# Scratch-slot accounting in the list scheduler, drain sums without a scratch tile, and matmuls onto pre-filled PSUM banks

A Trainium2 kernel in Tile, reviewed for correctness before it was run.

## The reference

~~~python
import math
import jax, jax.numpy as jnp
from jax import lax
import numpy as np
D_MODEL = 2048
BATCH = 1
SEQ = 256
DEPTH = 2
MIX_WIDTH = D_MODEL
GLA_HEADS = 8
GLA_DV = (MIX_WIDTH // 2) // GLA_HEADS
GLA_DK = GLA_DV // 2
GLA_GATE_RANK = 16
GLA_GATE_TAU = 16.0
GLA_CHUNK = 64
SB_HEADS = 8
SB_DH = (MIX_WIDTH // 2) // SB_HEADS
SB_BLOCK = 128
D_FF = 4 * D_MODEL
EPS = 1e-6
COL_SIZES = (
    GLA_HEADS * GLA_DK,
    GLA_HEADS * GLA_DK,
    GLA_HEADS * GLA_DV,
    GLA_HEADS * GLA_DV,
    GLA_GATE_RANK,
    SB_HEADS * SB_DH,
    SB_HEADS * SB_DH,
    SB_HEADS * SB_DH,
)
D_IN = sum(COL_SIZES)
COL_SPLITS = tuple(int(v) for v in np.cumsum(COL_SIZES)[:-1])
kernel_name = "hybrid_gla_stickbreaking_parallel_heads"
def rms_norm(x, g):
    xf = x.astype(jnp.float32)
    y = xf * lax.rsqrt(jnp.mean(xf * xf, axis=-1, keepdims=True) + EPS)
    return (y * g.astype(jnp.float32)).astype(x.dtype)
def split_heads(t, n_heads):
    b, s, _ = t.shape
    return t.reshape(b, s, n_heads, -1).transpose(0, 2, 1, 3)
def gla_chunked(q, k, v, log_a):
    b_, h_, t_, dk = q.shape
    dv = v.shape[-1]
    n = t_ // GLA_CHUNK
    f32 = jnp.float32
    q = q.astype(f32).reshape(b_, h_, n, GLA_CHUNK, dk) * (dk ** -0.5)
    k = k.astype(f32).reshape(b_, h_, n, GLA_CHUNK, dk)
    v = v.astype(f32).reshape(b_, h_, n, GLA_CHUNK, dv)
    g = log_a.astype(f32).reshape(b_, h_, n, GLA_CHUNK, dk)
    bcum = jnp.cumsum(g, axis=3)
    b_last = bcum[:, :, :, -1:, :]
    q_e = q * jnp.exp(bcum)
    k_e = k * jnp.exp(-bcum)
    causal = jnp.tril(jnp.ones((GLA_CHUNK, GLA_CHUNK), dtype=bool))
    scores = jnp.einsum('bhncd,bhnsd->bhncs', q_e, k_e)
    scores = jnp.where(causal, scores, 0.0)
    o_intra = jnp.einsum('bhncs,bhnse->bhnce', scores, v)
    k_dec = k * jnp.exp(b_last - bcum)
    u = jnp.einsum('bhncd,bhnce->bhnde', k_dec, v)
    decay = jnp.exp(b_last[:, :, :, 0, :])
    def step(state, inp):
        d, uu = inp
        return d[..., None] * state + uu, state
    s0 = jnp.zeros((b_, h_, dk, dv), f32)
    _, s_prev = lax.scan(step, s0, (jnp.moveaxis(decay, 2, 0), jnp.moveaxis(u, 2, 0)))
    s_prev = jnp.moveaxis(s_prev, 0, 2)
    o_inter = jnp.einsum('bhncd,bhnde->bhnce', q_e, s_prev)
    return (o_intra + o_inter).reshape(b_, h_, t_, dv)
def stick_breaking_attention(q, k, v):
    b_, h_, t_, d = q.shape
    n_blocks = t_ // SB_BLOCK
    qf = q.astype(jnp.float32)
    kf = k.astype(jnp.float32)
    vf = v.astype(jnp.float32)
    scale = 1.0 / math.sqrt(d)
    key_pos = jnp.arange(t_)
    def one_block(i):
        start = i * SB_BLOCK
        qb = lax.dynamic_slice_in_dim(qf, start, SB_BLOCK, axis=2)
        z = jnp.einsum('bhqd,bhkd->bhqk', qb, kf) * scale
        q_pos = start + jnp.arange(SB_BLOCK)
        mask = key_pos[None, :] < q_pos[:, None]
        log_beta = jax.nn.log_sigmoid(z)
        log_1m = jnp.where(mask, jax.nn.log_sigmoid(-z), 0.0)
        suffix = lax.cumsum(log_1m, axis=3, reverse=True) - log_1m
        a = jnp.where(mask, jnp.exp(log_beta + suffix), 0.0)
        return jnp.einsum('bhqk,bhkd->bhqd', a, vf)
    out = lax.map(one_block, jnp.arange(n_blocks))
    return jnp.moveaxis(out, 0, 2).reshape(b_, h_, t_, d)
def hybrid_layer(x, attn_norm, w_in, w_gate_up, b_gate, gla_out_norm,
                 sb_q_norm, sb_k_norm, sb_out_norm, w_o, mlp_norm, w_up, w_down):
    b_, s_, _ = x.shape
    h = rms_norm(x, attn_norm)
    proj = jnp.einsum('bsd,de->bse', h, w_in)
    g_q, g_k, g_v, g_gate, g_lr, s_q, s_k, s_v = jnp.split(proj, COL_SPLITS, axis=-1)
    gate_logits = jnp.einsum('bsr,re->bse', g_lr, w_gate_up) + b_gate
    log_a = jax.nn.log_sigmoid(gate_logits.astype(jnp.float32)) / GLA_GATE_TAU
    o_gla = gla_chunked(split_heads(g_q, GLA_HEADS), split_heads(g_k, GLA_HEADS),
                        split_heads(g_v, GLA_HEADS), split_heads(log_a, GLA_HEADS))
    o_gla = rms_norm(o_gla.transpose(0, 2, 1, 3), gla_out_norm).astype(x.dtype)
    o_gla = o_gla * jax.nn.silu(g_gate.reshape(b_, s_, GLA_HEADS, GLA_DV))
    o_gla = o_gla.reshape(b_, s_, GLA_HEADS * GLA_DV)
    sq = rms_norm(split_heads(s_q, SB_HEADS), sb_q_norm)
    sk = rms_norm(split_heads(s_k, SB_HEADS), sb_k_norm)
    o_sb = stick_breaking_attention(sq, sk, split_heads(s_v, SB_HEADS))
    o_sb = rms_norm(o_sb.transpose(0, 2, 1, 3), sb_out_norm).astype(x.dtype)
    o_sb = o_sb.reshape(b_, s_, SB_HEADS * SB_DH)
    mixed = jnp.concatenate([o_gla, o_sb], axis=-1)
    x = x + jnp.einsum('bse,ed->bsd', mixed, w_o)
    hm = rms_norm(x, mlp_norm)
    up = jnp.square(jax.nn.relu(jnp.einsum('bsd,df->bsf', hm, w_up)))
    return x + jnp.einsum('bsf,fd->bsd', up, w_down)
def setup_inputs(seed: int = 0) -> dict:
    key = jax.random.key(seed)
    ks = jax.random.split(key, 16)
    f32 = jnp.float32
    nrm = lambda k, shape, s: jax.random.normal(k, shape, f32) * s
    gain = lambda k, shape: 1.0 + 0.02 * jax.random.normal(k, shape, f32)
    return {
        "x": jax.random.normal(ks[0], (BATCH, SEQ, D_MODEL), f32),
        "attn_norm": gain(ks[1], (DEPTH, D_MODEL)),
        "w_in": nrm(ks[2], (DEPTH, D_MODEL, D_IN), D_MODEL ** -0.5),
        "w_gate_up": nrm(ks[3], (DEPTH, GLA_GATE_RANK, GLA_HEADS * GLA_DK), GLA_GATE_RANK ** -0.5),
        "b_gate": nrm(ks[4], (DEPTH, GLA_HEADS * GLA_DK), 0.1),
        "gla_out_norm": gain(ks[5], (DEPTH, GLA_DV)),
        "sb_q_norm": gain(ks[6], (DEPTH, SB_DH)),
        "sb_k_norm": gain(ks[7], (DEPTH, SB_DH)),
        "sb_out_norm": gain(ks[8], (DEPTH, SB_DH)),
        "w_o": nrm(ks[9], (DEPTH, MIX_WIDTH, D_MODEL), MIX_WIDTH ** -0.5),
        "mlp_norm": gain(ks[10], (DEPTH, D_MODEL)),
        "w_up": nrm(ks[11], (DEPTH, D_MODEL, D_FF), D_MODEL ** -0.5),
        "w_down": nrm(ks[12], (DEPTH, D_FF, D_MODEL), D_FF ** -0.5),
    }
def reference(x, attn_norm, w_in, w_gate_up, b_gate, gla_out_norm, sb_q_norm,
              sb_k_norm, sb_out_norm, w_o, mlp_norm, w_up, w_down):
    for l in range(DEPTH):
        x = hybrid_layer(x, attn_norm[l], w_in[l], w_gate_up[l], b_gate[l], gla_out_norm[l],
                         sb_q_norm[l], sb_k_norm[l], sb_out_norm[l], w_o[l],
                         mlp_norm[l], w_up[l], w_down[l])
    return x
_drawn_inputs = setup_inputs
def setup_inputs(seed=0):
    import zlib
    import numpy as np
    out = dict(_drawn_inputs(seed))
    spreads = {}
    factors = {'b_gate': 2.973,
     'gla_out_norm': 6.064,
     'sb_q_norm': 7.746,
     'sb_k_norm': 8.0,
     'sb_out_norm': 3.82}
    for name, (base, spread) in spreads.items():
        noise = np.random.default_rng([zlib.crc32(name.encode()), seed]).standard_normal(out[name].shape)
        drawn = base * np.exp(spread * noise) if base else spread * noise
        out[name] = __import__('jax').numpy.asarray(drawn.astype(out[name].dtype))
    for name, factor in factors.items():
        out[name] = (out[name] * factor).astype(out[name].dtype)
    return out
~~~

## The kernel before

This version deadlocked:

~~~text
DeadlockException: Deadlock detected!
Tile raw_1018_4806 (needed by I-4807, InstDMACopy from kernel.py::805) is waiting for a slot of tag 'raw' of pool 'weights' (bufs=3); all of that tag's slots are held by raw_952_4501, raw_980_4634, raw_984_4658.
Tile t2_1012_4782 (needed by I-4783, InstTensorTensor from kernel.py::348) is waiting for a slot of tag 't2' of pool 'temps' (bufs=5); all of that tag's slots are held by t2_1002_4747, t2_1004_4754, t2_1006_4766, t2_1010_4776, t2_997_4731.
Tile raw2_1033_4873 (needed by I-4874, InstDMACopy from kernel.py::805) is waiting for a slot of tag 'raw2' of pool 'mlp_603' (bufs=2); all of that tag's slots are held by raw2_1025_4833, raw2_973_4606.
If the tiles on a line above must be live at the same time, raise bufs= for their tag or give some of them another tag.
  line 1438, in kernel: nc = build({n: (arrays[f"in_{n}_dram"].shape, arrays[f"in_{n}_dram"].dtype) for n in _INS})
  line 1431, in build: with tile.TileContext(nc) as tc:
~~~

Parts that the change does not touch are left out, as marked.

~~~python
import heapq
import math
from contextlib import ExitStack, nullcontext
import concourse.bass as bass
import concourse.tile as tile
from concourse import mybir
from concourse._compat import with_exitstack
from concourse.masks import make_identity
F32 = mybir.dt.float32
F32R = mybir.dt.float32r
BF16 = mybir.dt.bfloat16
AF = mybir.ActivationFunctionType
ALU = mybir.AluOpType
AX = mybir.AxisListType
P = 128
EPS = 1e-6
WARM0, WARM1 = 8, 13
T2 = 5
STEPS = [0, 0, 1, 1, 1, 2, 3, 1, 3, 2, 3, 3, 4, 4, 5, 5, 6, 5, 5, 6, 6, 6, 7, 7]
LOADS = [0, 1, 2, 3, 4, 5, 6, 7]
FAST = (1, 3, 5, 6)
FEWER = [0, 0, 1, 1, 1, 2, 3, 1, 3, 2, 3, 3, 4, 4, 5, 5, 6, 6, 6, 6, 7, 7], (1, 3, 6)
ADDED = (2, 7)
BIG = ("up", "down", "iv", "ik", "iq")
DEPTH = 2
D = 2048
T = 256
NT = T // P
KT = D // P
DFF = 4 * D
H = 8
DK = 64
DV = 128
CHUNK = 64
RANK = 16
GATE_TAU = 16.0
NEG = -1e30
C_GQ, C_GK, C_GV, C_GG = 0, 512, 1024, 2048
C_LR = 3072
C_SQ, C_SK, C_SV = 3088, 4112, 5136
AHEAD = {"iv": C_SV, "ik": C_SK, "iq": C_GQ}
class Plan:
    GAP = 0.06
    class Piece:
        def __init__(self, engine, length, fn, deps, lag):
            self.engine, self.length, self.fn, self.lag = engine, length, fn, lag
            self.deps = deps
            self.users = []
            self.after = []
    def __init__(self):
        self.pieces = []
    def add(self, engine, length, fn, *deps, lag=0.0):
        flat = []
        for d in deps:
            flat.extend(d if isinstance(d, (list, tuple)) else [d])
        self.pieces.append(Plan.Piece(engine, length, fn, [d for d in flat if d], lag))
        return self.pieces[-1]
    def run(self):
        for p in self.pieces:
            p.deps = p.deps + p.after
            for d in p.deps:
                d.users.append(p)
        t = 0.0
        for p in self.pieces:
            if p.engine == "PE":
                p.due = t
                t += p.length
        wait = {p: len(p.deps) for p in self.pieces}
        topo = [p for p in self.pieces if not p.deps]
        for p in topo:
            for u in p.users:
                wait[u] -= 1
                if not wait[u]:
                    topo.append(u)
        assert len(topo) == len(self.pieces)
        for p in reversed(topo):
            if p.engine != "PE":
                p.due = min([u.due for u in p.users], default=t) - p.length - p.lag - self.GAP
        line = {e: [p for p in self.pieces if p.engine == e] for e in ("PE", "SP", "POOL")}
        free = dict.fromkeys(("PE", "SP", "POOL", "DVE", "ACT"), 0.0)
        left = {p: len(p.deps) for p in self.pieces}
        at = dict.fromkeys(self.pieces, 0.0)
        ready = {"DVE": [], "ACT": []}
        order, events, count = [], [], 0
        for p in self.pieces:
            if not p.deps:
                events.append((0.0, count, p))
                count += 1
        came = set()
        while events:
            now, _, p = heapq.heappop(events)
            if p is not None:
                if p.engine in ready:
                    heapq.heappush(ready[p.engine], (p.due, count, p))
                else:
                    came.add(p)
                count += 1
            for e in free:
                if free[e] > now + 1e-9:
                    continue
                if e in ready:
                    if not ready[e]:
                        continue
                    p = heapq.heappop(ready[e])[2]
                elif line[e] and line[e][0] in came:
                    p = line[e].pop(0)
                else:
                    continue
                order.append(p)
                free[e] = now + p.length
                heapq.heappush(events, (free[e], count, None))
                count += 1
                for u in p.users:
                    at[u] = max(
                        at[u], free[e] + p.lag + (0.0 if u.engine == e else self.GAP)
                    )
                    left[u] -= 1
                    if not left[u]:
                        heapq.heappush(events, (at[u], count, u))
                        count += 1
        assert len(order) == len(self.pieces)
        for p in order:
            if p.fn:
                p.fn()
        return max(free.values())
@with_exitstack
def trunk_kernel(
# ... lines 128 to 143 left out
):
    nc = tc.nc
    PSUM = bass.MemoryType.PSUM
# ... lines 147 to 150 left out
    cpool = ctx.enter_context(tc.tile_pool(name="const", bufs=1, side="right"))
    xpool = ctx.enter_context(tc.tile_pool(name="resid", bufs=1, side="right"))
    apool = ctx.enter_context(tc.tile_pool(name="acts", bufs=17))
    ppool = ctx.enter_context(tc.tile_pool(name="parts", bufs=4))
    wpool = ctx.enter_context(tc.tile_pool(name="weights", bufs=3, side="right"))
    tpool = ctx.enter_context(tc.tile_pool(name="temps", bufs=2, side="right"))
    spool = ctx.enter_context(tc.tile_pool(name="stats", bufs=6, side="right"))
    pools = {}
    scopes = {}
    def open_scope(space, **want):
# ... lines 161 to 163 left out
        for key, bufs in want.items():
            pools[key] = es.enter_context(
                tc.tile_pool(
# ... lines 167 to 171 left out
    def act_tile(dt, shape=(P, 4, T)):
        return apool.tile(list(shape), dt, tag="act", name=nm("act"))
    def ps_tile():
        return pools["ps"].tile([P, 512], F32, tag="ps", name=nm("ps"))
    def acc_tile():
        return pools["acc"].tile([P, 2, 512], F32, tag="acc", name=nm("acc"))
    ATT = ("wg", "ident16", "mask16", "tri", "nones", "gmask", "reset", "v4", "lr", "lrT", "ha", "hh", "hl", "hA", "on", "dec", "S", "kdz", "row", "bc", "eg")
    MLP = ("whi5", "dlo", "sxh", "sx", "ts", "raw2")
    MANUAL = {mybir.EngineType.PE, mybir.EngineType.DVE, mybir.EngineType.Activation}
    def tmp(tag, shape, dt=F32, bufs=2):
        pool = pools["att"] if tag in ATT else pools["mlp"] if tag in MLP else tpool
        return pool.tile(list(shape), dt, tag=tag, name=nm(tag), bufs=bufs)
    def att_psum():
        open_scope("psum", acc=2, ps=4)
    def new_bank(m):
        return pools["m"].tile([P, 512], F32, tag=f"m{m}", name=nm(f"m{m}_"))
    unused = {}
    def mlp_psum(first):
        order = (2, 4, 3, 8) if first else (3, 8, 2, 4)
        open_scope("psum", m=1)
        unused.update((m, new_bank(m)) for m in (*order, 1, 6, 5, 7))
    def bank(m):
        return unused.pop(m, None) or new_bank(m)
    att_psum()
    def stat(n):
        return spool.tile([P, n], F32, tag=f"st{n}", name=nm("st"))
# ... lines 198 to 200 left out
    ident = cpool.tile([P, P], F32, name="ident")
# ... lines 202 to 244 left out
    NA = KT * DEPTH
    NB = NA + 4 * DEPTH
    graw = {}
    gcol = [cpool.tile([P, NA], F32, name="gcol_a"), cpool.tile([P, NB], F32, name="gcol_b")]
# ... lines 249 to 271 left out
    gqk = cpool.tile([P, DEPTH], F32, name="gqk")
# ... lines 273 to 284 left out
    xb = [xpool.tile([P, NT, 512], F32, name=f"xb{n}") for n in range(4)]
# ... lines 286 to 297 left out
    def tick():
# ... lines 299 to 302 left out
        with ExitStack() as es:
            for ins in newest.values():
                es.enter_context(tc.issue_after(ins))
            for h in due:
                h[1]()
    def inv_rms_parts(ss, n, width):
        v, y, t, t2, rr = stat(n), stat(n), stat(n), stat(n), stat(n)
        def mean():
# ... lines 311 to 318 left out
        return rr, (mean, root, step)
    def inv_rms(ss, n, width):
        rr, parts = inv_rms_parts(ss, n, width)
        for part in parts:
# ... lines 323 to 336 left out
    def fast(i):
        return i in FAST
    def forms(op, i, t, tag):
        keep = tag is None
        e = []
# ... lines 342 to 366 left out
    def operand_parts(op, n, h2, key, l, place):
# ... lines 368 to 385 left out
        def low():
            d = op.t[i]
            for j, (src, g) in enumerate(got):
                nc.vector.scalar_tensor_tensor(
                    d[:, j, 1, :], src, g, f32(d[:, j, 0, :]), ALU.mult, ALU.subtract
                )
        def scaled(t=None):
            t = tmp("t2", [P, 2, T], bufs=T2) if t is None else t
            for j, (src, g) in enumerate(got):
# ... lines 395 to 397 left out
    turned0 = {}
    def norm_operand(op, n, key, l, between=None):
        both = [operand_parts(op, n, h2, key, l, ps_tile) for h2 in range(2)]
        got = None
# ... lines 402 to 420 left out
        return got
    def norm_squares(n, ssq):
        for tt in range(NT):
            junk = tmp("t2", [P, 512], bufs=T2)
# ... lines 425 to 431 left out
    def new_ssq():
        return spool.tile([P, NT, 4], F32, tag="ssq", name=nm("ssq"), bufs=2)
# ... lines 434 to 446 left out
    def weight_parts(w2d, r0, c0, kt, width, fine=False, halves=1, order=lambda k: None):
        full = 2048 // kt
        raw = wpool.tile([P, kt, full], F32, tag="raw", name=nm("raw"))
# ... lines 450 to 453 left out
        for s in range(2):
            hk = kt // 2
            hi = ppool.tile([P, hk, full], F32R, tag="whi", name=nm("whi"), bufs=4)
            lo = ppool.tile([P, hk, full], F32R, tag="wlo", name=nm("wlo"), bufs=4)
# ... lines 458 to 468 left out
            yield hi, lo
    def unit(op, w2d, row0, c0, width, groups=(0, 1, 2, 3), hooks={}, fine=0, split=False, order=lambda i, k: None):
        acc = acc_tile()
        ng = len(groups)
# ... lines 473 to 529 left out
    def join(acc):
# ... lines 531 to 533 left out
        return t
    def head_sums(ss, src, nh):
        sq = tmp("t2", [P, 512], bufs=T2)
        nc.scalar.activation(sq[:, : nh * P], src, AF.Square)
# ... lines 538 to 540 left out
    def mul_heads(dst, src, rr, nh):
# ... lines 542 to 546 left out
        )
    def sb_qk(acc, c, nh, h0, rst, scale, dst, wait, nat=None):
        w = nh * P
        made = nat is None
        nat = act_tile(F32, (P, NT, 512)) if made else nat
        ss = stat(NT * nh)
        def part(tt):
            if made:
                nc.scalar.activation(
# ... lines 556 to 583 left out
    def sb_scores(qT, kT, h):
# ... lines 585 to 600 left out
        W = 3 * T
# ... lines 602 to 613 left out
    def sb_weights(za, zb, sph, spl):
# ... lines 615 to 624 left out
        A = tmp("hA", [P, 3 * T], bufs=1)
# ... lines 626 to 628 left out
    def sb_out(po, j, A, v, h):
# ... lines 630 to 640 left out
        )
    def norm_pair(po, o=None):
        o = tmp("on", [P, 512], bufs=2) if o is None else o
        nc.scalar.activation(o, po, AF.Copy)
        ss = stat(4)
        head_sums(ss, o, 4)
        mul_heads(o, o, inv_rms(ss, 4, P), 4)
        return o
    def to_operand(op, i, o, gcol):
# ... lines 650 to 657 left out
        nc.vector.scalar_tensor_tensor(
            d[:, :, 1, :], s, gcol, f32(d[:, :, 0, :]), ALU.mult, ALU.subtract
        )
    def values(acc, v):
# ... lines 662 to 675 left out
    def ordered(l, units, hT, rst, ug, gates_t, mixed=None, ons=None):
        ahead = l + 1 < DEPTH
        wl = w_in[max(l, 0)]
        wn = w_in[l + 1] if ahead else None
        open_scope("sbuf", mlp=1)
        hm = Operand()
# ... lines 682 to 684 left out
        add = plan.add
        MM, TR, V2, V1, A2, A1 = 0.227, 0.108, 1.15, 0.61, 1.0, 0.55
        RING, LOWS, ADDS, RAWS = 5, 4, 2, 5
        LAND = 7.0
        ADD = 6.0
        def combine(dst, a, b, op=ALU.add):
            nc.vector.tensor_tensor(dst, a, b, op)
        def vector(dst, a, b, *deps, op=ALU.add):
            return add("DVE", V1, lambda: combine(dst(), a(), b(), op), *deps)
        def unit_order(u):
            kind, _, n2 = units[u]
            if kind == "g":
                return [i // 2 for i in range(8)], ()
            if kind == "o":
                pairs = ((4, 5, 6, 7, 0, 1, 2, 3), (4, 5, 6, 0, 7, 1, 2, 3))[n2]
                return [j for j in pairs for _ in range(4 if j < 2 else 2)], (0, 1)
            return FEWER if u and units[u - 1][0] == "down" and kind == "iv" else (STEPS, FAST)
        def step_banks(u, j, is_fast):
            kind = units[u][0]
            if kind == "g":
                return (1, 6), (1, 6)
            if kind in BIG and j in ADDED and not by_columns(u, j):
                return ((2, 4, 3, 8),) * 2
            return ((2, 3), (5, 7), (1, 6), (4,)) if is_fast else ((2, 4), (3, 8))
        banks = {}
        free = {}
        whi, wlo, dlo, raws = [], [], [], []
        up, done = {}, {}
        x_done = {}
        before = [add("PE", 12 * MM, None) for _ in range(RING)]
        for p in before:
            whi.append([p])
        wlo.extend([p] for p in before[-LOWS:])
        gate_done = {}
        def copy_first(tt):
            nc.scalar.activation(
                gates_t[0][:, tt, :], ug[:, tt, :], AF.Copy,
                scale=1.0 if l < 0 else rst[:, tt : tt + 1],
            )
            if tt:
                mlp_psum(l > 0)
        def squares(n, ss):
            return add("ACT", 2 * A1, lambda: norm_squares(n, ss), x_done[n])
        def norm_end(sq, ss):
            tot = stat(NT)
            rr, (mean, root, step) = inv_rms_parts(tot, NT, D)
            def total():
                nc.vector.tensor_reduce(tot, ss, AX.X, ALU.add)
                mean()
            a = add("DVE", 0.3, total, sq)
            b = add("ACT", 0.6, root, a)
            return rr, add("DVE", 0.4, step, b)
        rr = rr_done = rst_done = None
        if l < 0:
            rst, rst_done = norm_end(before[-1:], ssq_first)
            st["rst"] = rst
        for tt in range(NT):
            gate_done[0, tt] = add(
                "ACT", A1, lambda tt=tt: copy_first(tt), before[-2], gate_done.get((0, 0))
            )
        def made(f, got, tag_fast, first):
            box = []
            def part(k):
                if not box:
                    box.extend(f())
                box[k]()
            e = first
            if tag_fast:
                e = add("DVE", 1.25, lambda: part(0), first)
            b = add("ACT", A1 * (2 if tag_fast else 1), lambda: part(1), e)
            return add("DVE", 1.1 if tag_fast else V1, lambda: part(2), b)
        def turned(n, h2, m, op, key, ll, sums=False):
            turn, high, low, scaled = operand_parts(op, n, h2, key, ll, lambda: bank(m))
            i = 2 * n + h2
            a = add("PE", 4 * TR, turn, x_done[n], free[m])
            if sums and fast(i):
                box = []
                b = add("ACT", A1, lambda: box.append(scaled()), a)
                free[m] = [b]
                return made(
                    lambda: forms(op, i, box[0], None if op is hT else "sxh"), None, True, b
                )
            b = add("ACT", A1, high, a)
            c = add("DVE", 1.0, low, b)
            free[m] = [b, c]
            return c
        def weights(u, i):
# ... lines 772 to 786 left out
        def load(u, i):
            box = []
            x = len(raws)
            def fn():
                if x % RAWS >= RAWS - 2:
                    box.append(tmp("raw2", [P, 2, 1024], bufs=2))
                else:
                    box.append(wpool.tile([P, 2, 1024], F32, tag="raw", name=nm("raw")))
# ... lines 795 to 811 left out
        def by_columns(u, i):
            return units[u][0] in BIG and i in ADDED and i == unit_order(u)[0][-1]
        def high_tile():
            if len(whi) % RING == 0:
                return lambda: tmp("whi5", [P, 2, 512], F32R, bufs=1)
            return lambda: ppool.tile([P, 2, 512], F32R, tag="whi", name=nm("whi"), bufs=RING - 1)
        def parts(src, readers, deps, n=2, by_dma=False):
# ... lines 819 to 823 left out
            def low():
                box["l"] = ppool.tile([P, 2, 512], F32R, tag="wlo", name=nm("wlo"), bufs=LOWS)
                nc.vector.tensor_tensor(
                    box["l"][:, :n], src(), f32(box["h"][:, :n]), ALU.subtract
                )
            def negated():
# ... lines 830 to 833 left out
            if by_dma:
                m = add("ACT", A2, negated, deps, dlo[-ADDS] if len(dlo) >= ADDS else [])
                lo = add("POOL", 2.7, add_weights, m, lag=ADD)
                dlo.append([])
                readers.extend((m, lo))
            h = add("ACT", A2 if n == 2 else A1, high, deps, whi[-RING], last.get("h"))
            whi.append([])
            if not by_dma:
                lo = add("DVE", V2 if n == 2 else V1, low, h, wlo[-LOWS], last.get("l"))
                last["l"] = lo
                wlo.append([])
                whi[-1].append(lo)
                readers.append(lo)
            last["h"] = h
            readers.append(h)
            return box, h, lo, [whi[-1], (dlo if by_dma else wlo)[-1]]
        last = {}
        sums13 = []
        def steps(u, j, is_fast, r, ld, readers):
            kind, q, _ = units[u]
            op = {"g": hT_now, "o": mixed, "up": hm, "down": up.get(q)}.get(kind, hT)
            def blk(k, tt, j=j):
                sl = slice(tt * P, (tt + 1) * P)
# ... lines 857 to 867 left out
            def row(k):
                return r()[:, k, :].rearrange("p (c n) -> p c n", c=2)
            if not is_fast:
                added = kind in BIG and j in ADDED
                if added and not by_columns(u, j):
                    for k in range(2):
                        yield parts(lambda k=k: row(k), readers, ld, by_dma=True), [
                            (m, [(blk(k, tt), c)])
                            for c, ms in enumerate(((2, 4), (3, 8)))
# ... lines 877 to 886 left out
            def w(k, c):
                return lambda: r()[:, k, c * 512 : (c + 1) * 512]
            def first():
                box["13"] = tmp("ts", [P, 2, 512], bufs=1)
                ends = r().rearrange("p k (c n) -> p (k c) n", c=2)[:, ::3, :]
                combine(box["13"], ends, w(0, 1)().unsqueeze(1).to_broadcast([P, 2, 512]))
            box = {}
            t13 = add("DVE", V2, first, ld, sums13[-1] if sums13 else [])
            t2 = vector(w(0, 1), lambda: box["13"][:, 0, :], w(1, 1), t13)
            sums13.append([])
            low = parts(lambda: row(1), readers, ld)
            yield low, [(2, [(blk(1, 0), 0)]), (3, [(ext(1), 1)])]
            t4 = vector(w(1, 0), w(0, 1), w(1, 0), t2, low[1:3])
            readers.extend((t13, t2, t4))
            yield parts(lambda: box["13"], sums13[-1], t13), [
                (5, [(ext(3) if kind in AHEAD else blk(0, 1), 0)]), (7, [(ext(2), 1)]),
            ]
            yield parts(lambda: row(0), readers, t2), [
                (1, [(blk(0, 0), 0)]), (6, [(ext(0), 1)]),
            ]
            yield parts(lambda: w(1, 0)().unsqueeze(1), readers, t4, 1), [
                (4, [(blk(1, 1), 0)]),
            ]
        def product(m, blocks, box, begin, end):
            if begin:
                banks[m] = bank(m)
            for i, (a, c) in enumerate(blocks):
                ah, al = a()
                h, lo = box["h"][:, c], box["l"][:, c]
                o = banks[m]
                nc.tensor.matmul(o, ah, h, start=begin and i == 0, stop=False)
                nc.tensor.matmul(o, ah, lo, start=False, stop=False)
                nc.tensor.matmul(o, al, h, start=False, stop=end and i + 1 == len(blocks))
        def bk(m):
            return lambda: banks[m]
        def residual(u):
            n2 = units[u][2]
            for c, ms in enumerate(((2, 4), (3, 8))):
                for tt, m in enumerate(ms):
                    def fill(n=2 * n2 + c, tt=tt, m=m):
                        banks[m] = bank(m)
                        nc.scalar.activation(banks[m], xb[n][:, tt, :], AF.Copy)
                    free[m] = [add("ACT", A1, fill, free[m], x_done.get(2 * n2 + c), gate_done[0, 1])]
        def drain(u):
            kind, q, n2 = units[u]
            onto = kind in ("o", "down")
            into = kind == "up"
            end = kind == "down" and q == 3 and l + 1 == DEPTH
            box = {}
            def y(h, tt):
                return lambda: (xb[2 * n2 + h] if onto else box[h])[:, tt, :]
            def copy():
                if not onto:
                    box[0], box[1] = act_tile(F32, (P, NT, 512)), act_tile(F32, (P, NT, 512))
                nc.scalar.activation(y(0, 0)(), banks[1], AF.Copy)
            def new_dw():
                box["w"] = tmp("t2", [P, 512], bufs=T2)
                combine(box["w"], banks[6], y(0, 0)(), ALU.subtract)
            def sums(p):
                c = add("ACT", A1, copy, p[1])
                w = add("DVE", V1, new_dw, c, p[6])
                a = vector(y(1, 0), bk(5), lambda: box["w"], w, p[5])
                b = vector(y(0, 1), bk(7), lambda: box["w"], w, p[7])
                d = vector(y(1, 1), bk(5), y(0, 1), b, p[5])
                free.update({1: [c], 6: [w], 5: [a, d], 7: [b]})
                box["s"] = (c, b, a, d)
            if kind in AHEAD:
                natural[kind] = box
            def half(h, p):
                got = box["r", h] = []
                for tt, m in enumerate(((2, 4), (3, 8))[h]):
                    minus = ALU.subtract if (h, tt) == (0, 1) else ALU.add
                    before = [box["s"][2 * h + tt]] + [box["s"][3]] * ((h, tt) == (0, 1))
                    def fn(tt=tt, m=m, minus=minus):
                        combine(y(h, tt)(), banks[m], y(h, tt)(), minus)
                        if end:
                            n = 2 * n2 + h
                            nc.sync.dma_start(ov[:, tt, n * 512 : (n + 1) * 512], xb[n][:, tt, :])
                    a = add("DVE", V1, fn, p[m], before)
                    free[m] = [a]
                    got.append(a)
                    if onto:
                        continue
                    def scaled(tt=tt):
# ... lines 971 to 973 left out
                        )
                    got[tt] = add("ACT", A1, scaled, a, rr_done if into else rst_done)
                if onto:
                    x_done[2 * n2 + h] = list(got)
            def turn(h):
                _, q, n2 = units[u]
                op = up.setdefault(q, Operand())
                for i, m in enumerate(((5, 7), (1, 6))[h]):
# ... lines 982 to 990 left out
                    def square(i=i):
                        box["t", h, i] = tmp("t2", [P, 2, T], bufs=T2)
                        nc.scalar.activation(
                            box["t", h, i].rearrange("p j t -> p (j t)"),
                            box["p", h, i], AF.Square,
                        )
                    a = add("PE", 4 * TR, turn_one, box["r", h], free[m])
                    sq = add("ACT", A1, square, a, box.get("sq"))
                    box["sq"] = sq
                    free[m] = [sq]
                    pair = 4 * n2 + 2 * h + i
                    done["down", q, pair] = made(
                        lambda i=i, pair=pair: forms(op, pair, box["t", h, i], "sx"),
                        None, fast(pair), sq,
                    )
            return sums, half, turn
        def gate(g):
            y = gates_t[g]
            ends = []
            for tt in range(NT):
                gx = lambda tt=tt: gates_t[g][:, tt, :]
                box = []
                def logs(gx=gx, box=box):
                    box.append(tmp("t2", [P, 512], bufs=T2))
                    nc.scalar.activation(box[0], gx(), AF.Abs)
                    nc.scalar.activation(box[0], box[0], AF.Exp, scale=-1.0)
                    nc.scalar.activation(box[0], box[0], AF.Ln, bias=1.0)
                def least(gx=gx, box=box):
                    nc.vector.scalar_tensor_tensor(
                        box[0], gx(), 0.0, box[0], ALU.min, ALU.subtract
                    )
                a = add("ACT", 3 * A1, logs, gate_done[g, tt], before[-1])
                b = add("DVE", V1, least, a)
                c = add(
                    "ACT", A1,
                    lambda box=box: nc.scalar.activation(box[0], box[0], AF.Exp), b,
                )
                ends.append(add("DVE", V1, lambda gx=gx, box=box: combine(gx(), gx(), box[0], ALU.mult), c))
            for hp in range(2):
                e = 2 * g + hp
                def gated(e=e, hp=hp):
                    o4 = ons[e].rearrange("p (h t d) -> p h t d", h=2, t=NT)
                    for tt in range(NT):
                        c = hp * 2 * P
                        nc.vector.tensor_tensor(
                            o4[:, :, tt, :], o4[:, :, tt, :],
                            gates_t[g][:, tt, c : c + 2 * P].rearrange("p (h d) -> p h d", d=P),
                            ALU.mult,
                        )
                m = (5, 7)[hp]
                box = []
# ... lines 1042 to 1053 left out
                def low(e=e, box=box):
                    d = mixed.t[e]
                    nc.vector.scalar_tensor_tensor(
                        d[:, :, 1, :], box[0], gcol, f32(d[:, :, 0, :]), ALU.mult, ALU.subtract
                    )
                def scaled(box=box):
                    box.append(tmp("t2", [P, 2, T], bufs=T2))
                    nc.scalar.activation(box[1], box[0], AF.Copy, scale=gcol)
                a = add("DVE", 0.7, gated, ends)
                turns.append((g, 4 * TR, turn, a, m, e, high, low, scaled, box))
        def turn_gated():
            g, cost, turn, a, m, e, high, low, scaled, box = turns.pop(0)
            p = add("PE", cost, turn, a, free[m])
            if e < 2:
                b = add("ACT", A1, scaled, p)
                free[m] = [b]
                done["o", 0, e] = made(lambda: forms(mixed, e, box[1], "sx"), None, True, b)
            else:
                b = add("ACT", A1, high, p)
                done["o", 0, e] = add("DVE", 0.7, low, b)
                free[m] = [b, done["o", 0, e]]
        def g_tail(p):
            gates_t.append(None)
            def copy(tt, m):
                if tt == 0:
                    gates_t[1] = act_tile(F32, (P, NT, 512))
                nc.scalar.activation(
                    gates_t[1][:, tt, :], banks[m], AF.Copy, scale=rst[:, tt : tt + 1]
                )
            for tt, m in enumerate((1, 6)):
                free[m] = [gate_done.get((1, 0))]
                gate_done[1, tt] = add("ACT", A1, lambda a=(tt, m): copy(*a), p[m], free[m])
                free[m] = [gate_done[1, tt]]
            gate(1)
        for m in (5, 7, 1, 6, 2, 4, 3, 8):
            free[m] = []
        hT_now = hT
        turns, tails = [], {}
        opened = [gate_done[0, 1]] if l < 0 else []
        if l < 0:
            for i in FAST:
                done[units[0][0], 0, i] = made(
                    lambda i=i: forms(hT, i, turned0[i], None), None, True, before[-2]
                )
        else:
            hT = Operand()
            gate(0)
        for u, (kind, q, n2) in enumerate(units):
            order, quick = unit_order(u)
            if kind != "g":
                tails[u] = drain(u)
            of_pair, uses = {j: 0 for j in order}, []
            for j in order:
                uses.append(step_banks(u, j, j in quick)[of_pair[j]])
                of_pair[j] += 1
            last_use = {m: k for k, ms in enumerate(uses) for m in ms}
            begun, p, running = set(), {}, {}
            filled = (2, 4, 3, 8) if kind in ("o", "down") else ()
            if filled:
                residual(u)
            was = units[u - 1] if u else None
            loads = LOADS if kind in BIG else list(dict.fromkeys(order))
            raw = {j: load(u, j) for j in loads}
            for k, j in enumerate(order):
                if j not in running:
                    running[j] = steps(u, j, j in quick, *raw[j])
                (box, h, lo, users), prods = next(running[j])
                ready = done.get((kind, q, j))
                for m, blocks in prods:
                    first, end = m not in begun, last_use[m] == k
                    begin = first and m not in filled
                    begun.add(m)
                    p[m] = add(
                        "PE", 3 * MM * len(blocks),
                        lambda a=(m, blocks, box, begin, end): product(*a),
                        h, lo, ready, free[m] if first else [], opened if u == 0 else [],
                    )
                    for tile_users in users:
                        tile_users.append(p[m])
                if kind == "g" and k == 4 or kind == "o" and n2 == 0 and k == 5:
                    turn_gated()
                    turn_gated()
                if k < 2 and was and was[0] == "up":
                    tails[u - 1][2](k)
                if k < 2 and was and was[0] == "o":
                    n = 2 * was[2] + k
                    for h2 in range(2):
                        done["up", 0, 2 * n + h2] = turned(
                            n, h2, ((5, 7), (1, 6))[k][h2], hm, "mlp", l, sums=True
                        )
                if 0 <= l < DEPTH - 1 and k < 2 and (units[u] == ("down", 3, 1) or kind == "iv"):
                    n = k + 2 * (kind == "iv")
                    for h2 in range(2):
                        done["iv", 0, 2 * n + h2] = turned(
                            n, h2, ((5, 7), (1, 6))[k][h2], hT, "attn", l + 1, sums=True
                        )
                if kind != "g" and k == max(last_use[m] for m in (5, 7, 1, 6)):
                    tails[u][0](p)
                for c, ms in enumerate(((2, 4), (3, 8))):
                    if kind != "g" and k == max(last_use[m] for m in ms):
                        tails[u][1](c, p)
            if kind == "g":
                g_tail(p)
            if kind == "o" and n2 == 1:
                rr, rr_done = norm_end([squares(n, ssq) for n in range(4)], ssq)
            if units[u] == ("down", 3, 1) and l + 1 < DEPTH:
                st["rst"], rst_done = norm_end([squares(n, ssq2) for n in range(4)], ssq2)
        with tc.manual_schedule(engines=MANUAL):
            plan.run()
        return hT
    hT = Operand()
    ssq_first = new_ssq()
    st = {}
# ... lines 1167 to 1169 left out
    wait_on_x(WARM0)
    st["first"] = norm_operand(hT, 0, "attn", 0, lambda: turn_gains(0))
    wait_on_x(WARM1)
    hooks = {}
    def next_x(n):
        load_x(n)
        with tc.issue_after(st["mm"]):
            norm_operand(hT, n, "attn", 0)
    for n, at in ((1, (0, 0)), (2, (0, 1)), (3, (1, 1))):
        hooks[at] = lambda n=n: next_x(n)
    for n in range(4):
        after((3, 5, 6, 7)[n], lambda n=n: norm_squares(n, ssq_first))
    def opening(i, k):
        if (i, k) == (0, 1):
            with tc.issue_after(newest["lo"]):
                st["second"]()
        return his[4 * i + (3 if i else max(1, k))]
    u0 = unit(hT, w_in[0], 0, C_GV, 512, hooks=hooks, fine=1, order=opening)
    natural["gv"] = act_tile(F32, (P, NT, 512))
    assert not held
    ordered(-1, layer_units(-1), hT, None, u0, [natural["gv"]])
    for l in range(DEPTH):
        wl = w_in[l]
# ... lines 1193 to 1198 left out
        if l == 0:
            load_small()
            after(5, finish_small)
            after(6, lambda: values(natural["gv"], natural["gv"]))
        def sb_heads(g, v, first):
            state = {}
            def scores(hp):
# ... lines 1206 to 1219 left out
        def keys(g, wait):
            kT[g] = act_tile(F32)
            sb_qk(None, 0, 4, 0, rst, None, kT[g], wait, natural["ik"][g])
        after(2, lambda: keys(0, 5))
        ua = unit(hT, wl, 0, C_LR, RANK + 2 * P)
# ... lines 1225 to 1278 left out
        qz = []
        def turned_pair(part, b):
            nat, pt = natural["iq"][part], ps_tile()
            for f in range(2):
# ... lines 1283 to 1335 left out
        def gla_pair(e, v, vc):
            pu = ps_tile()
            S = tmp("S", [P, 3, P], bufs=3)
# ... lines 1339 to 1409 left out
_INS = [
# ... lines 1411 to 1413 left out
_OUTS = [((1, 256, 2048), "float32")]
def build(shapes):
# ... lines 1416 to 1420 left out
    for name in _INS:
        shape, dtype = shapes[name]
        args.append(
            nc.dram_tensor(
# ... lines 1425 to 1427 left out
    for i, (shape, dtype) in enumerate(_OUTS):
        dt = _mybir.dt.from_np(_np.dtype(dtype))
        args.append(nc.dram_tensor(f"out_{i}_dram", shape, dt, kind="ExternalOutput").ap())
# ... lines 1431 to 1441 left out
~~~

## The change

The planner that fixes the order of PE, VectorE and ScalarE work now also tracks the five `t2` scratch slots. A piece that creates a `t2` tile starts only once every user of the tile it replaces has ended, so the emitted order can run with `bufs=T2`. The drain of a unit keeps its intermediate difference in `y(1, 0)` instead of a scratch tile, which lowers the demand for slots. Matmuls that accumulate onto a bank ScalarE has filled with the residual pass `skip_group_check`, since no `start=True` opens their group.

~~~diff
--- before.py
+++ after.py
@@ -46,8 +46,9 @@
             self.engine, self.length, self.fn, self.lag = engine, length, fn, lag
             self.deps = deps
             self.users = []
             self.after = []
+            self.temps = []
     def __init__(self):
         self.pieces = []
     def add(self, engine, length, fn, *deps, lag=0.0):
         flat = []
@@ -81,8 +82,12 @@
         left = {p: len(p.deps) for p in self.pieces}
         at = dict.fromkeys(self.pieces, 0.0)
         ready = {"DVE": [], "ACT": []}
         order, events, count = [], [], 0
+        ends, temps = {}, []
+        def room(p, now):
+            old = temps[max(0, len(temps) - T2) : max(0, len(temps) + len(p.temps) - T2)]
+            return all(r is p or ends.get(r, math.inf) <= now for users in old for r in users)
         for p in self.pieces:
             if not p.deps:
                 events.append((0.0, count, p))
                 count += 1
@@ -98,17 +103,23 @@
             for e in free:
                 if free[e] > now + 1e-9:
                     continue
                 if e in ready:
-                    if not ready[e]:
+                    held = []
+                    while ready[e] and not room(ready[e][0][2], now):
+                        held.append(heapq.heappop(ready[e]))
+                    p = heapq.heappop(ready[e])[2] if ready[e] else None
+                    for h in held:
+                        heapq.heappush(ready[e], h)
+                    if p is None:
                         continue
-                    p = heapq.heappop(ready[e])[2]
+                    temps.extend(p.temps)
                 elif line[e] and line[e][0] in came:
                     p = line[e].pop(0)
                 else:
                     continue
                 order.append(p)
-                free[e] = now + p.length
+                ends[p] = free[e] = now + p.length
                 heapq.heappush(events, (free[e], count, None))
                 count += 1
                 for u in p.users:
                     at[u] = max(
@@ -723,9 +734,11 @@
             )
             if tt:
                 mlp_psum(l > 0)
         def squares(n, ss):
-            return add("ACT", 2 * A1, lambda: norm_squares(n, ss), x_done[n])
+            p = add("ACT", 2 * A1, lambda: norm_squares(n, ss), x_done[n])
+            p.temps = [[p], [p]]
+            return p
         def norm_end(sq, ss):
             tot = stat(NT)
             rr, (mean, root, step) = inv_rms_parts(tot, NT, D)
             def total():
@@ -741,9 +754,9 @@
         for tt in range(NT):
             gate_done[0, tt] = add(
                 "ACT", A1, lambda tt=tt: copy_first(tt), before[-2], gate_done.get((0, 0))
             )
-        def made(f, got, tag_fast, first):
+        def made(f, got, tag_fast, first, temp=True):
             box = []
             def part(k):
                 if not box:
                     box.extend(f())
@@ -751,9 +764,14 @@
             e = first
             if tag_fast:
                 e = add("DVE", 1.25, lambda: part(0), first)
             b = add("ACT", A1 * (2 if tag_fast else 1), lambda: part(1), e)
-            return add("DVE", 1.1 if tag_fast else V1, lambda: part(2), b)
+            c = add("DVE", 1.1 if tag_fast else V1, lambda: part(2), b)
+            if tag_fast:
+                e.temps = [[c]]
+            if temp:
+                first.temps = [[c]]
+            return c
         def turned(n, h2, m, op, key, ll, sums=False):
             turn, high, low, scaled = operand_parts(op, n, h2, key, ll, lambda: bank(m))
             i = 2 * n + h2
             a = add("PE", 4 * TR, turn, x_done[n], free[m])
@@ -906,18 +924,21 @@
             ]
             yield parts(lambda: w(1, 0)().unsqueeze(1), readers, t4, 1), [
                 (4, [(blk(1, 1), 0)]),
             ]
-        def product(m, blocks, box, begin, end):
+        def product(m, blocks, box, begin, end, onto=False):
             if begin:
                 banks[m] = bank(m)
             for i, (a, c) in enumerate(blocks):
                 ah, al = a()
                 h, lo = box["h"][:, c], box["l"][:, c]
-                o = banks[m]
-                nc.tensor.matmul(o, ah, h, start=begin and i == 0, stop=False)
-                nc.tensor.matmul(o, ah, lo, start=False, stop=False)
-                nc.tensor.matmul(o, al, h, start=False, stop=end and i + 1 == len(blocks))
+                last = end and i + 1 == len(blocks)
+                for x, w, first, stop in (
+                    (ah, h, begin and i == 0, False), (ah, lo, False, False), (al, h, False, last),
+                ):
+                    nc.tensor.matmul(
+                        banks[m], x, w, start=first, stop=stop, skip_group_check=onto
+                    )
         def bk(m):
             return lambda: banks[m]
         def residual(u):
             n2 = units[u][2]
@@ -938,16 +959,13 @@
             def copy():
                 if not onto:
                     box[0], box[1] = act_tile(F32, (P, NT, 512)), act_tile(F32, (P, NT, 512))
                 nc.scalar.activation(y(0, 0)(), banks[1], AF.Copy)
-            def new_dw():
-                box["w"] = tmp("t2", [P, 512], bufs=T2)
-                combine(box["w"], banks[6], y(0, 0)(), ALU.subtract)
             def sums(p):
                 c = add("ACT", A1, copy, p[1])
-                w = add("DVE", V1, new_dw, c, p[6])
-                a = vector(y(1, 0), bk(5), lambda: box["w"], w, p[5])
-                b = vector(y(0, 1), bk(7), lambda: box["w"], w, p[7])
+                w = vector(y(1, 0), bk(6), y(0, 0), c, p[6], op=ALU.subtract)
+                b = vector(y(0, 1), bk(7), y(1, 0), w, p[7])
+                a = vector(y(1, 0), bk(5), y(1, 0), b, p[5])
                 d = vector(y(1, 1), bk(5), y(0, 1), b, p[5])
                 free.update({1: [c], 6: [w], 5: [a, d], 7: [b]})
                 box["s"] = (c, b, a, d)
             if kind in AHEAD:
@@ -1025,8 +1043,9 @@
                     "ACT", A1,
                     lambda box=box: nc.scalar.activation(box[0], box[0], AF.Exp), b,
                 )
                 ends.append(add("DVE", V1, lambda gx=gx, box=box: combine(gx(), gx(), box[0], ALU.mult), c))
+                a.temps = [[ends[-1]]]
             for hp in range(2):
                 e = 2 * g + hp
                 def gated(e=e, hp=hp):
                     o4 = ons[e].rearrange("p (h t d) -> p h t d", h=2, t=NT)
@@ -1092,9 +1111,9 @@
         opened = [gate_done[0, 1]] if l < 0 else []
         if l < 0:
             for i in FAST:
                 done[units[0][0], 0, i] = made(
-                    lambda i=i: forms(hT, i, turned0[i], None), None, True, before[-2]
+                    lambda i=i: forms(hT, i, turned0[i], None), None, True, before[-2], False
                 )
         else:
             hT = Operand()
             gate(0)
@@ -1124,9 +1143,9 @@
                     begin = first and m not in filled
                     begun.add(m)
                     p[m] = add(
                         "PE", 3 * MM * len(blocks),
-                        lambda a=(m, blocks, box, begin, end): product(*a),
+                        lambda a=(m, blocks, box, begin, end, m in filled): product(*a),
                         h, lo, ready, free[m] if first else [], opened if u == 0 else [],
                     )
                     for tile_users in users:
                         tile_users.append(p[m])
~~~

## The check

The check is the build for the chip, then a run in the instruction-level simulator with its race detector on. The run must end, and the outputs must be finite and agree with the reference within bounds. The ways it can end:

A. it passes
B. a data race: two accesses to the same memory (SBUF, PSUM or DRAM) that nothing orders, a PSUM bank conflict among them
C. a semaphore race: a wait that different increments can meet, or an increment or clear that is not ordered with a wait and can change what the wait sees
D. deadlock or hang: instructions wait on each other for ever, whether the build finds the cycle, the simulator stops, or the run times out
E. NaN or inf turns up in an output or on the way
F. wrong values: finite, but they differ from the reference by more than the check allows
G. a read of memory that was never written or still holds another tile's data, or an access out of bounds
H. the build refuses the kernel: no space, an operand or instruction that the hardware rules do not allow, or a check of the builder such as low-precision accumulation
I. the chip stops the program with an error

## The review, before the run

**`t2` slots (the earlier deadlock).** `room` takes the tiles that the next allocations would replace, `temps[len-5 : len-5+n]`, and demands `ends.get(r, math.inf) <= now` for their users. Every such user is therefore earlier in `order`. The emitted sequence needs at most five live `t2` tiles when executed serially, so in-order engines cannot lock on this tag.

This holds only if every `t2` in the plan is declared:
- `squares` makes two tiles, declared as `[[p],[p]]`.
- `scaled` in `turned` and `turn_gated`, and `square` in `turn`, are covered by `first.temps`.
- The VectorE tile in `forms` (line 348 in the old message) is covered by `e.temps`.
- `logs` in `gate` is covered by `a.temps`, last user `ends[-1]`.
- `new_dw` is gone.
- The opening passes `temp=False`. Its `first` is a PE placeholder and `turned0` exists before the plan.

In each case the declared user depends on every earlier user.

**Can the planner itself stall?** The model is FIFO. A fast operand takes a slot at `first`, and its `c` needs a second slot at `e`. Four other allocations between `first` and `e` would make `e` wait for its own `c`, and `assert len(order) == len(self.pieces)` would fire.
- `turn`: at most `sq2`, `sq3` fall between `sq1` and `e1`. For pairs 5 and 6 the gap is two or three.
- `g` unit: `f1` and two `logs`, so three.
- After `o` and `down 3`: `squares` costs two each, and two of them would make four. They become ready at `x_done`. The competing `first` must still wait for a PE step of about 2.7 and two transposes of 0.43, so at least one `squares` should go first. That leaves at most three.
- A VectorE backlog that defers `e3` past `e1`, `sq4`, `sq5` and `sq6` would need a whole unit without an idle slot.

It is tight but appears to hold. Retries are triggered, because the event at `free[e]` has exactly the value of `ends[p]`.

**Drain algebra.** `w`: y10 = bank6 − y00. `b`: y01 = bank7 + y10. `a`: y10 = bank5 + y10, ordered after `b`. `d`: y11 = bank5 + y01. This equals the old result. `free` still lists the readers of banks 1, 6, 5 and 7. `box["s"]` keeps the order (c, b, a, d) that `half` indexes. Each VectorE instruction has one PSUM input.

`half(0,0)` overwrites y00 without a plan edge to `w`. However, `w` is ready no later in practice and has the earlier due time, as before the change.

For `o` and `down`, y is `xb`. The fill reads `xb` before the first product of banks 2, 4, 3 and 8. Those products precede the last use of bank 1 on the PE line, so `copy` cannot overtake the fill.

**Filled banks: the place that deserves the least trust.** `begin = first and m not in filled`, so these banks never get `start=True`. By the Trainium skill's "PSUM — Partial Sum Buffer", a ScalarE write does not change the written bits, and a matmul without a start overwrites where a bit is clear.
- From the second filled unit on, all 512 columns were written by earlier full-width products, so the bits are set.
- For the first `o` of each layer, the bits come from the attention phase's `acc` tiles. `mlp_psum` orders 2, 4, 3, 8 ahead of the others, which suggests that they land on the four `acc` banks.
- If the last unit in each `acc` slot was 512 wide, the residual survives. If it was a narrow one, as `RANK + 2 * P` is, the columns beyond it would lose x.
- The unit preceding the gate unit is not shown. The flip of order for `l > 0` fits one extra value unit in that layer, and a 512-wide value unit just before the gate is the likelier arrangement.

**Other points.** In `product`, the start and stop flags match the old ones matmul by matmul. The whi, wlo, dlo and raw rings are untouched. No act tiles are added.

A 62%, B 2%, C 1%, D 11%, E 1%, F 14%, G 2%, H 6%, I 1%.

Forecast: A

## The result

The version passed the check.

## Why

**The `t2` slots.** The message of the earlier build shows where the trouble was. By their numbers, the five holders (`t2_997_4731`, `t2_1002_4747`, `t2_1004_4754`, `t2_1006_4766`, `t2_1010_4776`) precede the waiter `t2_1012_4782` in code order. That waiter belongs to an `InstTensorTensor`. Its order is fixed by `manual_schedule`, so a reader that would free a slot cannot overtake it on the same engine.

The new rule keeps the sixth live tile out of the order. `temps.extend(p.temps)` runs in the same step as `order.append(p)`, so the list has the order in which the tiles are written. `room` requires every declared user of the tile five places back to satisfy `ends.get(r, math.inf) <= now`. Those users are then earlier in `order`. By induction at most five declared tiles are live at any point of that order, whatever the real timing is.

A small slip breaks this. With `e.temps = [[c]]` left out, the tile of a fast form is not counted. Five declared tiles plus that one make six, which can bring back the wait of the earlier message (not run).

`raw` and `raw2` were also stuck. Their `bufs` and readers are untouched and their waits are gone, so they most likely followed from the blocked VectorE line. The evidence does not say whether `room` alone, or dropping `new_dw` alone, would have been enough.

**The planner's own stall.** If every ready piece were held for ever, `assert len(order) == len(self.pieces)` would stop the build. It did not fire. The margin is unknown.

**The drain.** `w` now lives in `y(1, 0)`, which `a` rewrites in place. `b` must read it first, and `a = vector(y(1, 0), bk(5), y(1, 0), b, p[5])` carries that edge. With `w` as the dependency, as before, `a` could be emitted first. `b` and `d` would then contain bank 5 once too often, giving wrong values (not run).

`half(0,0)` rewrites `y(0, 0)`, which `w` reads, and no plan edge joins the two. Both need `c`. The lists end in a step that is not fast (`7, 7` in `STEPS`, `3` in the `o` order). So the last product of bank 2 follows that of bank 6 on the PE line, and `w` is ready no later. While both wait in the ready heap, `due` decides, and `w` heads the longer chain.

Removing the scratch tile helps here too. A declared `t2` on `w` would let `room` hold `w` while `half(0,0)` passes it. `w` would then subtract an already finished quarter (not run).

For `o` and `down`, `w` writes into `xb`. The fill of bank 3 copied that part of x out before bank 3's first product, which precedes the last product of bank 6.

**The filled banks.** `begin = first and m not in filled` means no start for banks 2, 4, 3 and 8, so the residual survives only where the written bits are set. The simulator follows those bits and the values agree, so they were set for these inputs. Which attention matmul set them for the first `o` unit is not visible.

`skip_group_check` leaves the start and stop flags as they were. The earlier version deadlocked at the build, so no run shows whether the check would have refused these matmuls.

## On a chip

The residual in banks 2, 4, 3 and 8 rests on written bits left by earlier matmuls. The Trainium skill's page "PSUM — Partial Sum Buffer" says that ScalarE writes do not change these bits and that a mistake gives wrong numbers without an error, so a run on a chip must still compare values. The lengths in the plan are estimates; they also shape the emitted order, but once that order is emitted an error in them affects speed, while the bound of five tiles depends only on the emitted order.

## The review in hindsight

The forecast was right. The deciding step was reading `room` as a statement about the emitted order ("Every such user is therefore earlier in `order`") and then matching every maker of a `t2` tile in the plan to a `temps` entry.

There are two gaps in the argument. On `half(0,0)` the review noted the missing edge to `w` and closed it, rightly but without an argument, with "`w` is ready no later in practice" and the earlier due time. The code allows a proof of readiness: both pieces depend on `c`, and `STEPS`, `FEWER` and the `o` order all end in a step that is not fast, so bank 2 ends after bank 6. It also did not ask whether the new holding rule could hold `w` itself back. It cannot, because `w` no longer makes a `t2` tile, and that makes the new drain more than a saving of slots.

The stall analysis ended at "tight but appears to hold". Some of its counts were estimates of timing, and the run closed that point, not the argument. Naming the filled banks as the least trusted place was fair, since the attention units that set the bits are left out.

## What to carry to other kernels

When a list scheduler fixes the order of in-order engines, let it count every tile of a limited tag in emission order, and require the last user of the tile that loses its slot to be already emitted. Check that each allocation is declared, because one uncounted tile is enough to exceed the slots.

A new rule that holds back ready pieces can also reverse pairs that were ordered only by readiness, so look for overwrites without an explicit edge. When a scratch tile becomes an in-place result, add an edge from each other reader of it to the instruction that rewrites it.
